# A change to a kernel

A Trainium2 kernel in Tile. Each change is traced through the code before it is run; then its result is given, and at the end why.

## The inputs

From the reference program:

~~~python
D_MODEL = 1024
BATCH = 1
SEQ = 1024
DEPTH = 2
N_POOL_LAYERS = DEPTH // 2
N_ATTN_LAYERS = DEPTH - N_POOL_LAYERS
POOL_WINDOWS = (2, 4, 8, 16)
N_POOL_GROUPS = len(POOL_WINDOWS)
POOL_GROUP_DIM = D_MODEL // N_POOL_GROUPS
BRANCHES = ((128, 1), (512, 4), (2048, 16))
N_BRANCHES = len(BRANCHES)
HEAD_DIM = 64
N_HEADS = D_MODEL // HEAD_DIM
D_ATTN = N_HEADS * HEAD_DIM
ATTN_BLOCK = 128
D_FF = 2816
CONV_WIDTH = 3
EPS = 1e-6
ADA_SCALE = 0.5
kernel_name = "yoco_pool_dilated_alibi_hybrid"
_drawn_inputs = setup_inputs
def setup_inputs(seed: int = 0) -> dict:
    key = jax.random.key(seed)
    ks = jax.random.split(key, 24)
    def nrm(k, shape, scale):
        return jax.random.normal(k, shape, jnp.float32) * scale
    D, F, G = D_MODEL, D_FF, N_BRANCHES
    return {
        "x": nrm(ks[0], (BATCH, SEQ, D), 1.0),
        "c": nrm(ks[1], (BATCH, D), 1.0),
        "ada_w": nrm(ks[2], (DEPTH, D, 6 * D), ADA_SCALE * D ** -0.5),
        "ada_b": nrm(ks[3], (DEPTH, 6 * D), 0.02),
        "norm1_g": 1.0 + nrm(ks[4], (DEPTH, D), 0.05),
        "norm2_g": 1.0 + nrm(ks[5], (DEPTH, D), 0.05),
        "pool_w_in": nrm(ks[6], (N_POOL_LAYERS, D, D), D ** -0.5),
        "pool_w_grp": nrm(ks[7], (N_POOL_LAYERS, N_POOL_GROUPS, POOL_GROUP_DIM, POOL_GROUP_DIM), POOL_GROUP_DIM ** -0.5),
        "pool_scale": 1.0 + nrm(ks[8], (N_POOL_LAYERS, D), 0.1),
        "pool_w_out": nrm(ks[9], (N_POOL_LAYERS, D, D), D ** -0.5),
        "kv_norm_g": 1.0 + nrm(ks[10], (D,), 0.05),
        "kv_ada_w": nrm(ks[11], (D, 2 * D), ADA_SCALE * D ** -0.5),
        "kv_ada_b": nrm(ks[12], (2 * D,), 0.02),
        "w_kv": nrm(ks[13], (D, 2 * G * D_ATTN), D ** -0.5),
        "attn_w_q": nrm(ks[14], (N_ATTN_LAYERS, D, G * D_ATTN), D ** -0.5),
        "attn_w_o": nrm(ks[15], (N_ATTN_LAYERS, D_ATTN, D), D_ATTN ** -0.5),
        "ffn_w_up": nrm(ks[16], (DEPTH, D, 2 * F), D ** -0.5),
        "ffn_conv_w": nrm(ks[17], (DEPTH, CONV_WIDTH, F), CONV_WIDTH ** -0.5),
        "ffn_conv_b": nrm(ks[18], (DEPTH, F), 0.02),
        "ffn_w_down": nrm(ks[19], (DEPTH, F, D), F ** -0.5),
        "final_g": 1.0 + nrm(ks[20], (D,), 0.05),
    }
def setup_inputs(seed=0):
    import zlib
    import numpy as np
    out = dict(_drawn_inputs(seed))
    spreads = {}
    factors = {'norm1_g': 3.693, 'norm2_g': 2.726, 'kv_norm_g': 6.883, 'kv_ada_b': 8.0, 'ffn_conv_b': 8.0}
    for name, (base, spread) in spreads.items():
        noise = np.random.default_rng([zlib.crc32(name.encode()), seed]).standard_normal(out[name].shape)
        drawn = base * np.exp(spread * noise) if base else spread * noise
        out[name] = __import__('jax').numpy.asarray(drawn.astype(out[name].dtype))
    for name, factor in factors.items():
        out[name] = (out[name] * factor).astype(out[name].dtype)
    return out
~~~

## The kernel

This version passes the check below. Parts that the changes do not touch are left out, as marked.

~~~python
import math
from contextlib import ExitStack
import concourse.bass as bass
import concourse.tile as tile
from concourse import mybir
from concourse.masks import make_identity
from concourse._compat import with_exitstack
F32 = mybir.dt.float32
F32R = mybir.dt.float32r
AF = mybir.ActivationFunctionType
ALU = mybir.AluOpType
PSUM = bass.MemoryType.PSUM
DRAM = bass.MemoryType.DRAM
D = 1024
S = 1024
KT = 8
# ... lines 17 to 26 left out
KQ = 4
# ... lines 28 to 47 left out
def trunk(ctx, tc, xT, prm, cvec, ada_w, ada_t, pw_in, pgrp, pw_out, wk, wv, wq, wo, wup, wdn, out):
    nc = tc.nc
    slopes = _slopes(3 * NH)
    cp = ctx.enter_context(tc.tile_pool(name="const", bufs=1))
    big = ctx.enter_context(tc.tile_pool(name="big", bufs=1))
    wp = ctx.enter_context(tc.tile_pool(name="wp", bufs=1))
    dp = ctx.enter_context(tc.tile_pool(name="dram", bufs=1, space=DRAM))
    psB_cm = tc.tile_pool(name="psB", bufs=2, space=PSUM)
    psB = psB_cm.__enter__()
    P = cp.tile([128, NPRM], F32, name="P")
# ... lines 58 to 61 left out
    ident = cp.tile([128, 128], F32, name="ident")
    make_identity(nc, ident)
    ones = cp.tile([128, 128], F32, name="ones")
    nc.gpsimd.memset(ones, 1.0)
    uid = [0]
    def nm(s):
        uid[0] += 1
        return f"{s}_{uid[0]}"
    Q = [f"q{i}" for i in range(16)]
    XT, HT = Q[0:4], [Q[4 + 2 * i:6 + 2 * i] for i in range(4)]
    DT = [Q[12:14], Q[14:16]]
    class Rows:
        def __init__(self, tags, dt, name):
            self.t = [big.tile([128, 2, 1024], dt, tag=t, name=nm(name)) for t in tags]
        def __getitem__(self, r):
            return self.t[r // 2][:, r % 2, :]
    def wload(src):
        raw = wp.tile([128, 1024], F32, tag="wraw", bufs=3, name=nm("wraw"))
        nc.sync.dma_start(raw, src)
        return raw
    def split(raw, hi, lo):
        nc.scalar.activation(hi, raw, AF.Copy)
        nc.vector.tensor_tensor(lo, raw, hi.bitcast(F32), op=ALU.subtract)
    def wprep(src, raw=None):
        raw = wload(src) if raw is None else raw
        hi = wp.tile([128, 1024], F32R, tag="whi", bufs=5, name=nm("whi"))
        lo = wp.tile([128, 1024], F32R, tag="wlo", bufs=5, name=nm("wlo"))
        split(raw, hi, lo)
        return hi, lo
    def xtiles(tags):
        return [big.tile([128, 2, 1024], F32, tag=t, name=nm("x")) for t in tags]
# ... lines 93 to 101 left out
    class Hid:
        def __init__(self, tags):
            self.t = [big.tile([128, 4, 512], F32R, tag=t, name=nm("h")) for t in tags]
        def g(self, c, part, kt):
            return self.t[4 * c + 2 * part + kt // 4][:, kt % 4, :]
    class Ops:
        NT = {"T1": 0, "T4": 1, "T2": 2, "T3": 3}
# ... lines 109 to 112 left out
        def sums(self, j):
            assert j == len(self.t)
            self.t.append([big.tile([128, 4, 512], F32R, tag=v, name=nm("ht")) for v in self.tags[j]])
            return self.t[j]
        def g(self, op, part, j):
            if op in self.NT:
                return self.t[j][part][:, self.NT[op], :]
            i = {"B11": 0, "B21": 1, "B22": 4}[op] + (part if op == "B22" else 2 * part)
            if self.b[i] is None:
                self.b[i] = big.tile([128, 4, 512], F32R, tag=self.btags[i], name=nm("hb"))
            return self.b[i][:, j, :]
    def newton(ps, n):
        vrw = cp.tile([128, 24], F32, tag="nv", bufs=1, name=nm("nv"))
        v, r, w = vrw[:, 0:n], vrw[:, 8:8 + n], vrw[:, 16:16 + n]
        nc.vector.tensor_scalar(v, ps[:, 0:n], 1.0 / D, EPS, op0=ALU.mult, op1=ALU.add)
        nc.scalar.activation(r, v, AF.Sqrt)
        nc.vector.reciprocal(r, r)
        nc.vector.tensor_tensor(w, r, r, op=ALU.mult)
        nc.vector.tensor_tensor(w, w, v, op=ALU.mult)
        nc.vector.tensor_scalar(w, w, -0.5, 1.5, op0=ALU.mult, op1=ALU.add)
        nc.vector.tensor_tensor(r, r, w, op=ALU.mult)
        return r
    class Norm:
        def __init__(self, tp, x, spill=None):
            self.tp, self.x, self.spill = tp, x, spill
            self.acc = [[None, None], [None, None]]
        def add(self, ft, c):
            k = ft % 2
            sq = self.tp.tile([128, 512], F32, tag="t2", name=nm("sq"))
            nc.scalar.activation(sq, xs(self.x, ft, c), AF.Square)
            if self.spill is not None:
                nc.scalar.dma_start(self.spill[128 * ft:128 * ft + 128, 512 * c:512 * c + 512], xs(self.x, ft, c))
            if self.acc[c][k] is None:
# ... lines 146 to 149 left out
        def rstd(self, c):
# ... lines 151 to 156 left out
            dg = self.tp.tile([128, 512], F32, tag="t2", name=nm("ndg"))
            for n in range(4):
                nc.vector.tensor_scalar(dg[:, 128 * n:128 * n + 128], ident, r[:, n:n + 1], None, op0=ALU.mult)
            yield
            ps = nbank("nrs")
            nc.tensor.matmul(ps, ones, dg, start=True, stop=True)
            rs = cp.tile([128, 512], F32, tag="rs", bufs=2, name=nm("rs"))
            nc.scalar.activation(rs, ps, AF.Copy)
            yield rs
        def scaled(self, ft, c, rs, A, pool=False):
            t, a = xs(self.x, ft, c), A[:, ft:ft + 1]
            if pool:
                nc.gpsimd.tensor_tensor(t, t, rs, op=ALU.mult)
                nc.gpsimd.tensor_scalar(t, t, a, None, op0=ALU.mult)
            else:
                nc.vector.scalar_tensor_tensor(t, t, a, rs, op0=ALU.mult, op1=ALU.mult)
            return t
        def parts(self, t, b, hi, lo):
            nc.scalar.activation(hi, t, AF.Identity, bias=b)
            nc.vector.scalar_tensor_tensor(lo, t, b, hi.bitcast(F32), op0=ALU.add, op1=ALU.subtract)
        def apply(self, c, rs, A, B, ops):
            if c == 0:
                for n, ft in enumerate((0, 4, 1, 5, 2, 6, 3, 7)):
                    op = ("B11", "B21")[ft // 4]
                    t = self.scaled(ft, 0, rs, A, pool=n % 2 == 1)
                    self.parts(t, B[:, ft:ft + 1], ops.g(op, 0, ft % 4), ops.g(op, 1, ft % 4))
                    yield
                return
            bd = cp.tile([128, 4], F32, tag="bd", bufs=1, name=nm("bd"))
            nc.vector.tensor_sub(bd, B[:, 4:8], B[:, 0:4])
            for j in range(4):
# ... lines 188 to 190 left out
                b2 = B[:, 4 + j:5 + j]
                hi, lo = ops.sums(j)
                t3 = self.tp.tile([128, 512], F32, tag="t2", name=nm("t3"))
                nc.vector.tensor_sub(t3, t22, t12)
                t2 = self.tp.tile([128, 512], F32, tag="t2", name=nm("t2"))
                nc.vector.tensor_add(t2, t3, t11)
                self.parts(t2, b2, hi[:, 2, :], lo[:, 2, :])
                t14 = self.tp.tile([128, 2, 512], F32, tag="t4", name=nm("t14"))
                nc.vector.tensor_sub(t14[:, 0, :], t12, t11)
                nc.vector.tensor_sub(t14[:, 1, :], t21, t2)
                split(t14, hi[:, 0:2, :], lo[:, 0:2, :])
                self.parts(t3, bd[:, j:j + 1], hi[:, 3, :], lo[:, 3, :])
                self.parts(t22, b2, ops.g("B22", 0, j), ops.g("B22", 1, j))
                yield
    cond = cp.tile([128, 8], F32, name="cond")
    nc.scalar.activation(cond, pc("c", 0, 8), AF.Silu)
    mods = cp.tile([128, 14 * 8], F32, name="mods")
    def mod(i):
        return mods[:, 8 * i:8 * i + 8]
    def ada_src(i):
        return ada_w[:, i * D:(i + 1) * D]
    def ada_bias(i):
        return pc(f"ada_b{i // 6}", (i % 6) * 8, 8) if i < 12 else pc("kv_ada_b", (i - 12) * 8, 8)
    class Ada:
        def __init__(self, i, tp, raws=None, ring=None, pool=False):
            self.i, self.tp, self.raws, self.ring, self.pool = i, tp, raws, ring, pool
            self.n = 1 if ring is None else 2
            self.accs = [tp.tile([128, D // self.n], F32, tag="t4" if ring is None else "t2", name=nm("adacc"))
                         for j in range(self.n)]
        def part(self, k0, k1):
            wd_ = D // self.n
            for kt in range(k0, k1):
                if self.raws is not None:
                    raw = self.raws[kt]
                else:
                    raw = self.tp.tile([128, 1024], F32, tag="t4", name=nm("araw")) if self.ring is None else \
                        self.ring[kt % 4]
                    nc.sync.dma_start(raw, ada_src(self.i)[128 * kt:128 * kt + 128, :])
                for j, acc in enumerate(self.accs):
                    rw = raw[:, wd_ * j:wd_ * j + wd_]
                    if self.pool:
                        nc.scalar.activation(acc if kt == 0 else rw, rw, AF.Copy, scale=cond[:, kt:kt + 1])
                        if kt > 0:
                            nc.gpsimd.tensor_add(acc, acc, rw)
                    elif kt == 0:
                        nc.vector.tensor_scalar(acc, rw, cond[:, 0:1], None, op0=ALU.mult)
                    else:
                        nc.vector.scalar_tensor_tensor(acc, rw, cond[:, kt:kt + 1], acc, op0=ALU.mult, op1=ALU.add)
        def fin(self, ps=None, o=0):
            i = self.i
            ps = psB.tile([128, 512], F32, tag="dn", name=nm("aps")) if ps is None else ps
            n = 8 // self.n
            for m in range(8):
                nc.tensor.matmul(ps[:, o + m:o + m + 1], self.accs[m // n][:, 128 * (m % n):128 * (m % n) + 128],
                                 ones[:, 0:1], start=True, stop=True)
            nc.vector.tensor_add(mod(i), ps[:, o:o + 8], ada_bias(i))
    def ada(i, tp, **kw):
        a = Ada(i, tp, **kw)
        a.part(0, KT)
        return a.fin
# ... lines 251 to 264 stand in the diff
                nc.scalar.activation(raw[:, w * k:w * k + w], raw[:, w * k:w * k + w], AF.Copy,
                                     accum_out=q[:, m, k:k + 1])
            yield
        nc.vector.reduce_sum(mod(i), q, axis=mybir.AxisListType.X)
        nc.vector.tensor_add(mod(i), mod(i), ada_bias(i))
        if i in scales:
            scaleg(i, scales[i])
    def scaleg(i, gname):
        nc.vector.scalar_tensor_tensor(mod(i), mod(i), 1.0, pc(gname, 0, 8), op0=ALU.add, op1=ALU.mult)
    def mm3(ps, whi, wlo, hhi, hlo, first, last):
        nc.tensor.matmul(ps, whi, hhi, start=first, stop=False)
        nc.tensor.matmul(ps, whi, hlo, start=False, stop=False)
        nc.tensor.matmul(ps, wlo, hhi, start=False, stop=last)
# ... lines 278 to 284 left out
    def down_pieces(rhs, ws, x, g, chunks=(0, 1), norm=None, out=None, wide=None):
        order = [(m, c) for m in range(8) for c in chunks] if norm is None else \
                [(m, c) for c in chunks for m in range(8)]
        for j, (m, c) in enumerate(order):
            n = len(rhs)
            cs = slice(512 * c, 512 * c + 512)
            if wide is None:
# ... lines 292 to 297 left out
            for i in range(n):
                mm3(ps, ws[i][0][:, ms], ws[i][1][:, ms], rhs[i][0][:, cs], rhs[i][1][:, cs], i == 0, i == n - 1)
            if out is not None:
                out(ps, xs(x, m, c), g[:, m:m + 1])
            elif wide is not None and len(chunks) == 2:
                if c == 1:
                    xf = xrow(x, m)
                    nc.vector.scalar_tensor_tensor(xf, pw, g[:, m:m + 1], xf, op0=ALU.mult, op1=ALU.add)
            else:
                nc.vector.scalar_tensor_tensor(xs(x, m, c), ps, g[:, m:m + 1], xs(x, m, c), op0=ALU.mult, op1=ALU.add)
            if norm is not None:
                norm.add(m, c)
            yield
    def down_last(ga, gb, x, g, norm, done):
        down(*gb, x, g, (0,), norm)
        def steps(c):
            r = norm.rstd(c)
            next(r)
            yield
            yield from done(c, next(r))
# ... lines 318 to 324 left out
    class Pair:
# ... lines 326 to 336 left out
        def begin(self):
            self.raw = wload(self.srca)
            hi, lo = wprep(None, self.raw)
            self.x, self.w = bank("pX"), bank("pW")
            self.product(self.x, (hi[:, 0:512], lo[:, 0:512]), "B11", True, True)
            self.product(self.w, (hi[:, 512:1024], lo[:, 512:1024]), "B21", True, True)
        def ahead(self, to, scale=1.0):
            self.kept = to
            hi, lo = wprep(self.srca)
            x = bank("pX")
            t = self.tp.tile([128, 1024], F32, tag="t4", name=nm("ah"))
            self.product(x, (hi[:, 0:512], lo[:, 0:512]), "B11", True, True)
            nc.scalar.activation(t[:, 0:512], x, AF.Copy, scale=scale)
            self.product(x, (hi[:, 512:1024], lo[:, 512:1024]), "B21", False, True)
            nc.scalar.activation(t[:, 512:1024], x, AF.Copy, scale=scale)
            nc.scalar.dma_start(to, t)
        def rest(self, evac):
            ah = self.kept is not None
            p1 = None
            if ah:
                self.raw = wload(self.srca)
                self.x, self.w = bank("pX"), None
                p1 = self.tp.tile([128, 512], F32, tag="t2", name=nm("p1"))
# ... lines 360 to 362 left out
            a = self.raw
# ... lines 364 to 377 left out
            split(a22, *w22)
# ... lines 379 to 382 left out
            self.product(x, half(w21, 0), "T2", ah, True)
            evac(6, x, w, y, p1)
            self.product(y, half(w21, 1), "T1", True, True)
            evac(5, x, w, y, p1)
            self.product(x, half(w34, 0), "T3", False, True)
            evac(7, x, w, y, p1)
            self.product(y, half(w34, 1), "B22", False, True)
            evac(3, x, w, y, p1)
            self.product(x, w22, "T4", False, True)
# ... lines 392 to 394 left out
    class Ffn:
# ... lines 396 to 398 left out
        def gate(self, i):
            at = big.tile([128, 2, 1024], F32, tag=self.slots["x"][2 + i % 2], name=nm("at"))
            a, t = at[:, 0, :], at[:, 1, :]
            v = self.tp.tile([128, 512], F32, tag="t2", name=nm("v1"))
            cw, cb = self.cw, self.cb
            def act(c):
                lo, hi = 512 * c, 512 * c + 512
                nc.scalar.activation(t[:, lo:hi], a[:, lo:hi], AF.Identity, bias=pc(cb, i), scale=pc(cw, 44 + i))
                for d in (1, 2):
                    o = d if c == 0 else 0
                    nc.vector.scalar_tensor_tensor(t[:, lo + o:hi], a[:, lo + o - d:hi - d], pc(cw, 22 * (2 - d) + i),
                                                   t[:, lo + o:hi], op0=ALU.mult, op1=ALU.add)
                nc.scalar.activation(t[:, lo:hi], t[:, lo:hi], AF.Silu)
            def evac(n, x, w, y, p1):
                if n == 1:
                    if p1 is not None:
                        nc.sync.dma_start(a[:, 0:512], ed[self.l, i][:, 512:1024])
                    else:
                        nc.scalar.activation(a[:, 0:512], x, AF.Copy)
                        nc.vector.tensor_tensor(a[:, 0:512], w, a[:, 0:512], op=ALU.add)
                    act(0)
                elif n in (6, 5):
                    o, ps = (a[:, 512:1024], x) if n == 6 else (v, y)
                    if p1 is not None:
                        nc.vector.tensor_tensor(o, ps, p1, op=ALU.add)
                    else:
                        nc.scalar.activation(o, ps, AF.Copy)
                elif n == 7:
                    nc.vector.tensor_tensor(v, x, v, op=ALU.add)
                elif n == 3:
                    nc.vector.tensor_tensor(a[:, 512:1024], y, a[:, 512:1024], op=ALU.add)
                    act(1)
                else:
                    if p1 is not None:
                        nc.vector.tensor_tensor(p1, x, p1, op=ALU.add)
                        x = p1
                    nc.vector.tensor_tensor(t[:, 0:512], x, t[:, 0:512], op=ALU.mult)
                    nc.vector.tensor_tensor(t[:, 512:1024], t[:, 512:1024], v, op=ALU.mult)
                    nc.gpsimd.dma_start(self.gd[i], t)
            return evac
        def up(self, late, bg={}, aw=None):
# ... lines 440 to 446 left out
            for i, p in enumerate(ps):
                p.rest(self.gate(i))
                if i in bg:
                    ada_steps(aw, bg[i])
        def down(self, norm, done, aw=None):
# ... lines 452 to 457 left out
            for n, tags in enumerate(sets):
                rhs, ws = [], []
                for tag in tags:
                    sl = big.tile([128, 2, 1024], F32R, tag=tag, name=nm("slab"))
                    split(wload(self.gd[i]), sl[:, 0, :], sl[:, 1, :])
                    rhs.append((sl[:, 0, :], sl[:, 1, :]))
                    ws.append(wprep(wdn[l][128 * i:128 * i + 128, :]))
                    i += 1
                if n < len(sets) - 1:
                    for m, _ in enumerate(down_pieces(rhs, ws, x, mod(6 * l + 5))):
                        if aw is not None and m < 6:
                            ada_steps(aw, 1)
            if aw is not None:
                ada_steps(aw, 99)
            return x, down_last(([], []), (rhs, ws), x, mod(6 * l + 5), norm, done)
    def temps_u():
        st = ExitStack()
        pools = {}
        for tag, bufs in (("s", 2), ("t4", 3), ("t2", 5), ("h5", 1), ("l5", 1)):
            pools[tag] = st.enter_context(tc.tile_pool(name="tu" + tag, bufs=bufs, reuse_waits="tile"))
        class TP:
            def tile(self, shape, dt, tag, name, bufs=None):
                return pools[tag].tile(shape, dt, tag=tag, name=name)
        return st, TP()
    wpd = dp.tile([D, D], F32, name="wpd")
# ... lines 483 to 498 left out
    def temps(name):
        class TP:
            def __init__(self, p4, p2):
                self.p4, self.p2 = p4, p2
            def tile(self, shape, dt, tag, name, bufs=None):
                return (self.p4 if tag == "t4" else self.p2).tile(shape, dt, tag=tag, name=name)
# ... lines 505 to 508 left out
    st0, tp = temps("ta")
# ... lines 510 to 513 left out
        gt[g] = tp.tile([128, 2, 256], F32, tag="t2", name=nm("gt"))
# ... lines 515 to 529 left out
    def fold_scale(g):
        for kt in (2 * g, 2 * g + 1):
            nc.vector.tensor_scalar(wrow(kt), wrow(kt), pc("pscale", kt), None, op0=ALU.mult)
# ... lines 533 to 542 left out
    def fold_out(g, pss):
        for ck in range(2):
            nc.scalar.activation(wrow(2 * g + ck), pss[ck], AF.Copy)
    def wscaled():
        hi = wp.tile([128, 1024], F32R, tag="whi", bufs=5, name=nm("whi"))
        lo = wp.tile([128, 1024], F32R, tag="wlo", bufs=5, name=nm("wlo"))
        return hi, lo
    def wscale(raw, hi, lo, kts=range(KT)):
        for kt in kts:
            k = slice(128 * kt, 128 * kt + 128)
            nc.scalar.activation(hi[:, k], raw[:, k], AF.Copy, scale=mod(1)[:, kt:kt + 1])
        for kt in kts:
            k = slice(128 * kt, 128 * kt + 128)
            nc.vector.scalar_tensor_tensor(lo[:, k], raw[:, k], mod(1)[:, kt:kt + 1], hi[:, k].bitcast(F32),
                                           op0=ALU.mult, op1=ALU.subtract)
    bw = cp.tile([128, 8], F32, name="bw")
    def wshift(raw, m, ps, i):
        for kt in range(KT):
            k = slice(128 * kt, 128 * kt + 128)
            nc.scalar.activation(raw[:, k], raw[:, k], AF.Copy, scale=mod(0)[:, kt:kt + 1])
        for n in (512, 256, 128):
            (nc.gpsimd if m in SHIFT_POOL else nc.vector).tensor_add(raw[:, 0:n], raw[:, 0:n], raw[:, n:2 * n])
        nc.tensor.matmul(ps[:, i:i + 1], raw[:, 0:128], ones[:, 0:1], start=True, stop=True)
        nc.vector.tensor_copy(bw[:, m:m + 1], ps[:, i:i + 1])
    us = {}
    def u_out(m, c, ps):
        if m not in us:
            us[m] = tp.tile([128, 1040], F32, tag="t4", name=nm("u"))
            nc.gpsimd.memset(us[m][:, 0:16], 0.0)
        nc.vector.tensor_tensor(us[m][:, 16 + 512 * c:528 + 512 * c], ps[:, 512 * c:512 * c + 512], rs[c], op=ALU.mult)
    with tc.manual_schedule(engines={nc.vector.engine, nc.tensor.engine, nc.sync.engine, nc.scalar.engine}):
# ... lines 574 to 585 left out
        fin1 = ada(1, tp, raws=[avs[kt // 4][kt % 4] for kt in range(KT)])
# ... lines 587 to 589 left out
        scaleg(1, "n1_0")
        h = Hid(Q[4:12])
        ups0 = [psA.tile([128, 1024], F32, tag="up", bufs=3, name=nm("ups")) for j in range(2)]
        acc = [None, None]
        for ft in range(KT):
            for r, w in zip(w0, w0s):
                wscale(r, *w, (ft,))
            for c in range(2):
                split(xs(x, ft, c), h.g(c, 0, ft), h.g(c, 1, ft))
            if ft == 0:
                fold_out(2, f2)
            sq = tp.tile([128, 1024], F32, tag="t4", name=nm("sq0"))
# ... lines 602 to 605 left out
            else:
                nc.gpsimd.tensor_tensor(sq, xf, xf, op=ALU.mult)
            if acc[k] is None:
# ... lines 609 to 627 left out
        dg = tp.tile([128, 1024], F32, tag="t4", name=nm("ndg"))
        for n in range(8):
            nc.vector.tensor_scalar(dg[:, 128 * n:128 * n + 128], ident, r[:, n:n + 1], None, op0=ALU.mult)
        ada0.part(4, KT)
        wscale(r3[1], *w3s[1])
        rs = [tp.tile([128, 512], F32, tag="t2", name=nm("rs0")) for c in range(2)]
        for c in range(2):
            rp = psB.tile([128, 512], F32, tag="dn", name=nm("rp"))
            nc.tensor.matmul(rp, ones, dg[:, 512 * c:512 * c + 512], start=True, stop=True)
            nc.scalar.activation(rs[c], rp, AF.Copy)
# ... lines 638 to 641 left out
    inv = cp.tile([128, 16], F32, name="inv")
    for t in range(16):
        nc.gpsimd.memset(inv[:, t:t + 1], 1.0 / (t + 1))
    xd = [dp.tile([D, S], F32, name=f"xd{i}") for i in range(3)]
    gd = [dp.tile([NF, 128, S], F32, name=f"gd{i}") for i in range(2)]
    SL0 = {"x": XT, "b": Q[4:10], "t": Q[10:16]}
    nrm0 = Norm(tp, x, xd[0])
    def done0(c, r):
        if c == 0:
# ... lines 651 to 653 left out
            scaleg(4, "n2_0")
        yield from nrm0.apply(c, r, mod(4), mod(3), hs1)
    def u_prep(g, raws):
        for j in range(2):
            nc.sync.dma_start(raws[j], pw_in[2 * g + j])
        ws = [wscaled() for j in range(2)]
        for j in range(2):
            wscale(raws[j], *ws[j])
        return ws
    def u_shift(g, raws):
        ps = psB.tile([128, 512], F32, tag="dn", name=nm("bps"))
        for j in range(2):
            wshift(raws[j], 2 * g + j, ps, j)
    def u_mm(g, ws):
        for j in range(2):
            ps = psA.tile([128, 1024], F32, tag="up", bufs=3, name=nm("ups"))
            for c in range(2):
                proj_chunk(ps[:, 512 * c:512 * c + 512], ws[j], h, c)
            for c in range(2):
                u_out(2 * g + j, c, ps)
    def pool_chunk(m, c, hi, lo, eng):
# ... lines 675 to 681 left out
            s2 = tp.tile([128, 528], F32, tag="t2", name=nm("s"))
# ... lines 683 to 686 left out
        t = tp.tile([128, 512], F32, tag="t2", name=nm("pl"))
        nc.vector.scalar_tensor_tensor(t, s[:, 16:], 1.0 / wnd, uc, op0=ALU.mult, op1=ALU.subtract)
        if c == 0:
            fx = cp.tile([128, 16], F32, tag="fx", bufs=1, name=nm("fx"))
            nc.vector.tensor_tensor(fx[:, :wnd], s[:, 16:16 + wnd], inv[:, :wnd], op=ALU.mult)
            nc.vector.tensor_sub(t[:, :wnd], fx[:, :wnd], u[:, 16:16 + wnd])
        split(t, hi[:, a:a + 512], lo[:, a:a + 512])
# ... lines 694 to 714 left out
    r0 = [wp.tile([128, 1024], F32, tag="wraw", bufs=3, name=nm("r0")) for j in range(2)]
    w0s = u_prep(0, r0)
    u_shift(0, r0)
    down(d1, wd1, x, mod(2))
# ... lines 719 to 722 left out
    down(d3, wd3, x, mod(2), wide=psA)
# ... lines 724 to 726 left out
    down(d2, wd2, x, mod(2), (0,), wide=psA)
    prev, pend = (d2, wd2), (d0, wdown(0))
    hs1 = Ops(SL0["b"], SL0["t"], XT)
    late = down_last(prev, pend, x, mod(2), nrm0, done0)
# ... lines 731 to 733 left out
    psU_cm = banks_u()
    st0, tp = temps_u()
    nrm0.tp = tp
    qd = dp.tile([24, 128, S], F32, name="qd")
    vd = dp.tile([S, 3 * D], F32, name="vd")
    od = dp.tile([NPAIR, 128, S], F32, name="od")
    sd = dp.tile([NPAIR, 3, 32, 128], F32, name="sd")
    cd = dp.tile([NPAIR, 3, 2, S], F32, name="cd")
    nrm = Norm(tp, None, xd[1])
    hs2 = Ops(SL0["b"], SL0["t"], XT)
    rms = [None, None]
    def done1(c, r):
# ... lines 746 to 761 stand in the diff
    f0 = Ffn(0, tp, hs1, SL0, xd[0], gd[0])
    aw = ada_run((5, 6, 7, 12, 13), "s")
    f0.up(late, {i: 1 for i in range(8, 18)}, aw)
    x, late = f0.down(nrm, done1, aw)
    def perm_view(ap, g, c=None):
        d = DILS[g]
        v = ap.rearrange("p (r j) -> p j r", r=d)
        if c is not None:
            n = 512 // d
            v = v[:, n * c:n * c + n, :]
        return v
    def nat_view(ap, g):
        return ap.rearrange("p (j r) -> p j r", r=DILS[g])
    def q_out(i):
        g = i // 4
        qt = [tp.tile([128, 1024], F32, tag="t4", name=nm("qt")) for _ in range(2)]
        def half(name):
            return tp.tile([128, 512], F32, tag="t2", name=nm(name))
        def put(n, c, ps, t):
            o, v = perm_view(qt[n], g, c), nat_view(ps, g)
            if t is None:
                nc.scalar.activation(o, v, AF.Copy, scale=0.125)
            else:
                nc.vector.scalar_tensor_tensor(o, v, 0.125, nat_view(t, g), op0=ALU.mult, op1=ALU.add)
        kept = {}
        def evac(n, x, w, y, p1):
            if n == 1 and p1 is not None:
                c11 = half("qc")
                nc.sync.dma_start(c11, ed[2, i][:, 512:1024])
                nc.scalar.activation(perm_view(qt[0], g, 0), nat_view(c11, g), AF.Copy)
            elif n in (1, 6, 5):
                kept[n] = half("qh")
                ps = y if n == 5 else x
                if p1 is not None:
                    nc.vector.scalar_tensor_tensor(kept[n], ps, 0.125, p1, op0=ALU.mult, op1=ALU.add)
                else:
                    nc.scalar.activation(kept[n], ps, AF.Copy, scale=0.125)
                if n == 1:
                    put(0, 0, w, kept[1])
            elif n == 7:
                put(1, 1, x, kept[5])
            elif n == 3:
# ... lines 804 to 809 left out
    hxd = dp.tile([KT, 128, 512], F32, name="hxd")
    td = {t: dp.tile([4, 128, 512], F32, name="t" + t) for t in ("T1", "T2", "T3", "T4")}
    hb12 = []
    def values(ops, bd):
        B = mod(12)
        NG = 3
        raws = {}
        def rawt(tag):
            if tag == "wraw":
                return wp.tile([128, 1024], F32, tag="wraw", bufs=3, name=nm("wraw"))
            return tp.tile([128, 1024], F32, tag="w4", name=nm("wraw"))
        def load(t, g, blk, kh, jh):
            nc.sync.dma_start(t, wv[g, blk, kh, jh])
            return t
# ... lines 824 to 831 stand in the diff
        def sums(g):
            r = raws[g]
            for jh in range(2):
                a11, a12, a21, a22 = (r[n][jh] for n in ("A11", "A12", "A21", "A22"))
                nc.vector.tensor_add(a22, a21, a22)
                nc.vector.tensor_sub(a21, a11, a21)
                nc.vector.tensor_sub(a11, a22, a11)
            r["S2"], r["S1"], r["S3"] = r["A11"], r["A22"], r["A21"]
        def sums4(g):
            r = raws[g]
            for jh in range(2):
                nc.vector.tensor_sub(r["A12"][jh], r["A12"][jh], r["S2"][jh])
            r["S4"] = r["A12"]
        def reload(g):
            if g < NG - 1:
                q = big.tile([128, 2, 1024], F32, tag=Q[2], name=nm("a22"))
                ts = [q[:, jh, :] for jh in range(2)]
            else:
                ts = [rawt("wraw") for jh in range(2)]
            raws[g]["A22"] = [load(ts[jh], g, 1, 1, jh) for jh in range(2)]
        def prep(g, n):
            return [wprep(None, raws[g][n][jh]) for jh in range(2)]
        def half(name):
            return tp.tile([128, 512], F32, tag="t2", name=nm(name))
        def raw(src):
# ... lines 857 to 871 stand in the diff
            nrm.parts(t, B[:, j:j + 1], hb12[0][:, j, :], hb12[1][:, j, :])
        def product(ps, w, op, t, start, stop):
            ts = slice(128 * t, 128 * t + 128)
            for j in range(4):
                hh, hl = ops.g(op, 0, j)[:, ts], ops.g(op, 1, j)[:, ts]
                wh, wl = (w[j // 2][i][:, 512 * (j % 2):512 * (j % 2) + 512] for i in range(2))
                kw = {"skip_group_check": True}
                nc.tensor.matmul(ps, hh, wh, start=start and j == 0, stop=False, **kw)
                nc.tensor.matmul(ps, hh, wl, start=False, stop=False, **kw)
# ... lines 881 to 918 stand in the diff
            for t in range(4):
                if i == 0:
                    X[t] = bank("vX")
                elif i in (1, 3):
                    Y[t] = bank("vY")
                x, y = X[t], Y.get(t)
                ps = y if i in (1, 3, 5) else x
                product(ps, ws[n], op, t, i in (0, 1, 3), True)
                if i == 0:
                    o[t] = half("vo")
                    nc.scalar.activation(o[t], x, AF.Copy)
                elif i == 1:
                    nc.vector.tensor_tensor(o[t], y, o[t], op=ALU.add)
                    store(o[t], g, 0, t, 0)
                elif i == 2:
                    u[t] = half("vu")
                    nc.scalar.activation(u[t], x, AF.Copy)
                elif i == 3:
                    v[t] = half("vv")
                    nc.scalar.activation(v[t], y, AF.Copy)
                elif i == 4:
                    nc.vector.tensor_tensor(v[t], x, v[t], op=ALU.add)
                    store(v[t], g, 1, t, 1)
                elif i == 5:
                    nc.vector.tensor_tensor(u[t], y, u[t], op=ALU.add)
                    store(u[t], g, 1, t, 0)
                else:
# ... lines 946 to 953 stand in the diff
            for c, v in enumerate((u, t)):
                nc.sync.dma_start(v, xd[1][128 * ft:128 * ft + 128, 512 * c:512 * c + 512])
                nc.vector.scalar_tensor_tensor(v, v, mod(13)[:, ft:ft + 1], rms[c], op0=ALU.mult, op1=ALU.mult)
            nc.scalar.dma_start(hxd[ft], t)
    def kv_sums(j, hx):
        t12, t22 = (tp.tile([128, 512], F32, tag="t2", name=nm("hxt")) for _ in range(2))
        nc.sync.dma_start(t12, hxd[j])
        nc.sync.dma_start(t22, hxd[j + 4])
        nc.vector.tensor_sub(t22, t22, t12)
        nc.scalar.dma_start(td["T3"][j], t22)
        nc.vector.tensor_sub(t12, t12, hx[0][:, j, :])
        nc.scalar.dma_start(td["T1"][j], t12)
        t2, t4 = (tp.tile([128, 512], F32, tag="t2", name=nm("hxt")) for _ in range(2))
        nc.vector.tensor_add(t2, t22, hx[0][:, j, :])
        nc.scalar.dma_start(td["T2"][j], t2)
        nc.vector.tensor_sub(t4, hx[1][:, j, :], t2)
        nc.scalar.dma_start(td["T4"][j], t4)
    if True:
# ... lines 972 to 978 left out
        for i, p in enumerate(ps_):
            if i == 3:
                hx = [big.tile([128, 4, 512], F32, tag=t, name=nm("hx")) for t in Q[2:4]]
# ... lines 982 to 984 left out
        hv = Ops(SL0["b"], SL0["t"], XT)
        B = mod(12)
        for ft in range(KT):
            op = ("B11", "B21")[ft // 4]
            nrm.parts(hx[ft // 4][:, ft % 4, :], B[:, ft:ft + 1], hv.g(op, 0, ft % 4), hv.g(op, 1, ft % 4))
        bd = cp.tile([128, 4], F32, tag="bd", bufs=1, name=nm("bd"))
        nc.vector.tensor_sub(bd, B[:, 4:8], B[:, 0:4])
        st0.close()
        st0 = ExitStack()
        vp = {t: st0.enter_context(tc.tile_pool(name="tv" + t, bufs=n, reuse_waits="tile"))
              for t, n in (("w4", 3), ("t2", 9), ("t4", 1))}
        class TV:
# ... lines 997 to 1003 stand in the diff
    psB = psB_cm.__enter__()
    bank_of[0] = lambda name: psB.tile([128, 512], F32, tag="dn", name=nm(name))
    with ExitStack() as st:
        psS = st.enter_context(tc.tile_pool(name="psS", bufs=2, space=PSUM, reuse_waits="tile"))
        tp = st.enter_context(tc.tile_pool(name="t4", bufs=1, reuse_waits="tile"))
        T = tp.tile([128, 256], F32, name="T")
        T2 = tp.tile([128, 128], F32, name="T2")
        Ti = tp.tile([128, 256], mybir.dt.int32, tag="ss", bufs=4, name="Ti")
        nc.gpsimd.iota(Ti, pattern=[[-1, 256]], base=128, channel_multiplier=1)
        nc.gpsimd.tensor_copy(T, Ti)
        nc.gpsimd.affine_select(out=T, in_=T, pattern=[[-1, 256]], compare_op=ALU.is_ge, fill=BIG, base=128,
                                channel_multiplier=1)
        nc.gpsimd.affine_select(out=T, in_=T, pattern=[[1, 256]], compare_op=ALU.is_ge, fill=BIG, base=0,
                                channel_multiplier=-1)
        nc.gpsimd.tensor_copy(T2, T[:, 128:256])
        nc.gpsimd.affine_select(out=T2[:, 0:64], in_=T2[:, 0:64], pattern=[[0, 64]], compare_op=ALU.is_ge, fill=BIG,
                                base=63, channel_multiplier=-1)
        class HK:
            def g(self, c, part, kt):
                if c == 1 and kt < 4:
                    return hb12[part][:, kt, :]
                return hv.g((("B11", "B21"), (None, "B22"))[c][kt // 4], part, kt % 4)
        hk = HK()
        kslab = Rows(Q[0:2], F32, "kslab")
        qslab = Rows(Q[10:12], F32, "qslab")
        vslab = Rows(Q[12:14], F32, "vslab")
        oslab = Rows(Q[14:16], F32, "oslab")
# ... lines 1031 to 1033 left out
        def load_qv(u):
            p, g, vv = kv_src(u)
            nc.sync.dma_start(qslab[u % 3], qd[8 * g + p])
            src = vd[:, D * g + 128 * p:D * g + 128 * p + 128]
            if g == 0:
                nc.sync.dma_start(vv, src.rearrange("(n i) c -> i n c", i=128))
            elif g == 1:
# ... lines 1041 to 1051 left out
        OT = (Q[2:4], Q[4:6])
        def o_prep(j):
            slab = Rows(OT[j % 2], F32R, "oslab2")
            ws = []
            for i in range(2):
                split(wload(od[2 * j + i]), slab[2 * i], slab[2 * i + 1])
                ws.append(wprep(wo[256 * j + 128 * i:256 * j + 128 * i + 128, :]))
            wos_[j] = ([(slab[0], slab[1]), (slab[2], slab[3])], ws)
        xo = []
        def o_out(ps, xm, g):
            if tail[0]:
                t = tp.tile([128, 512], F32, tag="ss", bufs=4, name=nm("ot"))
                nc.scalar.activation(t, ps, AF.Copy, scale=g)
                nc.gpsimd.tensor_add(xm, xm, t)
            else:
                nc.vector.scalar_tensor_tensor(xm, ps, g, xm, op0=ALU.mult, op1=ALU.add)
        def pieces():
            ws = {}
            def prep(u):
                if u < NU and u not in ws:
                    ws[u] = wprep(wk[8 * (u % 3) + u // 3])
            seq = [(u, c) for u in range(NU - 3) for c in range(2)]
            seq += [(u, c) for c in range(2) for u in range(NU - 3, NU)]
            for u, c in seq:
                while u - 4 >= cur[0]:
                    yield
                prep(u)
                prep(u + 1)
                ps = bank("kps")
                for kt in range(KT):
                    k = slice(128 * kt, 128 * kt + 128)
                    mm3(ps, ws[u][0][:, k], ws[u][1][:, k], hk.g(c, 0, kt), hk.g(c, 1, kt),
                        kt == 0, kt == KT - 1)
                    if kt == KT - 1:
                        g = u % 3
                        nc.scalar.activation(perm_view(kslab[u % 4], g, c), nat_view(ps, g), AF.Copy)
                        if c == 1:
                            kdone[u] = True
                            ws.pop(u)
                    if kt % 2 == 1:
                        yield
                if (u, c) == (NU - 1, 0):
                    o_prep(0)
            xo.extend(xload(Q[6:10], xd[1]))
            for j in range(3):
                if j < 2:
                    o_prep(j + 1)
                yield from down_pieces(*wos_[j], xo, mod(8), (0, 1) if j < 2 else (0,), out=o_out)
# ... lines 1100 to 1111 left out
        class Unit:
            def __init__(self, u):
# ... lines 1114 to 1120 left out
                for hh in range(2):
                    sl = slopes[NH * self.g + 2 * self.p + hh] * DILS[self.g]
                    bias = tp.tile([128, 256], F32, tag="bias", bufs=4, name=nm("bias"))
                    if self.g == 2:
                        nc.gpsimd.tensor_scalar(bias[:, :128], T2, -sl, 0.0, op0=ALU.mult, op1=ALU.add)
                    else:
                        nc.gpsimd.tensor_scalar(bias, T, -sl, 0.0, op0=ALU.mult, op1=ALU.add)
                    self.bias.append(bias)
            def scores(self, grp):
# ... lines 1130 to 1138 left out
                for hh in range(2):
                    sc, ss = st[hh]
                    for n, o, w_ in grp:
                        bb = self.bias[hh][:, :128] if self.g == 2 else self.bias[hh][:, 256 - w_:]
                        nc.vector.tensor_tensor_reduce(ss[:, o:o + w_], sc[:, o:o + w_], bb, op0=ALU.add, op1=ALU.max,
                                                       scale=1.0, scalar=-3e38,
                                                       accum_out=stt[:, 8 * hh + n:8 * hh + n + 1])
                    a, b = 8 * hh + grp[0][0], 8 * hh + grp[-1][0] + 1
                    nc.vector.tensor_scalar(ngm[:, a:b], stt[:, a:b], -1.0, None, op0=ALU.mult)
                    for n, o, w_ in grp:
                        i = 8 * hh + n
                        nc.scalar.activation(ss[:, o:o + w_], ss[:, o:o + w_], AF.Exp, bias=ngm[:, i:i + 1],
                                             accum_out=stt[:, 16 + i:17 + i])
# ... lines 1152 to 1163 left out
            def values(self, grp, pts):
                for n, o, w_ in grp:
                    nb = w_ // 128
                    for j in range(nb):
                        for hh in range(2):
                            hs = slice(64 * hh, 64 * hh + 64)
                            nc.tensor.matmul(self.pv[hs, 128 * n:128 * n + 128], self.vv[:, n + 1 - nb + j, hs],
                                             pts[hh][:, o + 128 * j:o + 128 * j + 128], start=j == 0, stop=j == nb - 1)
            def end(self):
                u, g, p = self.u, self.g, self.p
                nc.scalar.activation(nat_view(oslab[u % 4], g), perm_view(self.pv, g), AF.Copy)
# ... lines 1175 to 1179 left out
        def combine(p):
            last = p == NPAIR - 1
            dq = nc.sync if last else nc.gpsimd
# ... lines 1183 to 1185 left out
            dq.dma_start(Rn[:, 0, :].rearrange("a (x i) -> a x i", x=4),
                         sd[p, 0].rearrange("(x n) i -> x (n i)", x=4).rearrange("x (a i) -> a x i", a=16))
            for g in (1, 2):
                dq.dma_start(R[:, g - 1, :].rearrange("a (x i) -> a x i", i=64 // DILS[g]),
# ... lines 1190 to 1201 left out
            nc.vector.tensor_tensor(z, e, Rn[:, :, 128:256], op=ALU.mult)
# ... lines 1203 to 1205 left out
            for g in range(3):
                nc.vector.tensor_tensor(z[:, g, :], e[:, g, :], M, op=ALU.mult)
            dq.dma_start(cd[p].rearrange("g h (a i) -> a (g h) i", a=16), z.rearrange("a g (h i) -> a (g h) i", h=2))
            o = [oslab[(3 * p + g) % 4] for g in range(3)]
            for g in range(3):
                cb = (qslab, vslab)[(3 * p + g) % 2][3] if g < 2 or not last else kslab[0]
                for hh in range(2):
                    dq.dma_start(cb[64 * hh:64 * hh + 64], cd[p, g, hh, :].partition_broadcast(64))
                nc.vector.tensor_tensor(o[g], o[g], cb, op=ALU.mult)
# ... lines 1215 to 1219 left out
        with tc.manual_schedule(engines={nc.tensor.engine}):
# ... lines 1221 to 1230 left out
            def finish(pr):
                unit, grp, pts = pr
                unit.values(grp, pts)
# ... lines 1234 to 1236 left out
            for i, (u, grp) in enumerate(steps):
# ... lines 1238 to 1243 left out
                if prev2 is not None:
# ... lines 1245 to 1249 left out
                if prev is not None:
# ... lines 1251 to 1264 left out
    st0, tp = temps_u()
    SL1 = {"x": Q[6:10], "b": (Q[0], Q[1], Q[10], Q[11], Q[12], Q[13]), "t": (Q[14], Q[15]) + tuple(Q[2:6])}
    nrm = Norm(tp, x, xd[2])
    hs3 = Ops(SL1["b"], SL1["t"], SL1["x"])
    def done2(c, r):
        yield from nrm.apply(c, r, mod(10), mod(9), hs3)
    slab = Rows(OT[1], F32R, "oslab2")
    ws = []
    for i in range(2):
        split(wload(od[6]) if i == 0 else olast, slab[2 * i], slab[2 * i + 1])
        ws.append(wprep(wo[768 + 128 * i:896 + 128 * i, :]))
    late = down_last(wos_[2], ([(slab[0], slab[1]), (slab[2], slab[3])], ws), x, mod(8), nrm, done2)
    nrmf = Norm(tp, None)
    def done3(c, r):
        for ft in range(KT):
            if ft % 2 == 0:
                ot = tp.tile([128, 2, 512], F32, tag="t4", name=nm("ot"))
            t = ot[:, ft % 2, :]
            if ft % 3 == 2:
                nc.gpsimd.tensor_tensor(t, xs(nrmf.x, ft, c), r, op=ALU.mult)
                nc.scalar.activation(t, t, AF.Copy, scale=pc("fin", ft))
            else:
                nc.vector.scalar_tensor_tensor(t, xs(nrmf.x, ft, c), pc("fin", ft), r, op0=ALU.mult, op1=ALU.mult)
# ... lines 1288 to 1341 left out
~~~

## The check

Each version is built for the chip and then run in the instruction-level simulator with its race detector on. The run must end, and the outputs must be finite and agree with the reference within bounds. A version can fail by a data race, a semaphore race, a deadlock, NaN or inf, wrong values, a read of memory that it has not written, or a refusal by the build. The simulator fills memory that was never written with NaN and refuses most reads of bytes that still belong to an earlier tile. Tile gives a tile its slot at its first write; tiles of one tag take their slots in the order in which the code first writes them, while other ready work may be reordered; a deadlock over slots is found when the kernel is built.

## Change 1, to the kernel above

~~~diff
--- before.py
+++ after.py
@@ -251,14 +251,9 @@
     def ada_dot(i, tp, condr, tag):
         q = cp.tile([128, 8, KQ], F32, tag="q", bufs=1, name=nm("q"))
         for m in range(8):
-            if tag in Q:
-                if m % 2 == 0:
-                    rw = big.tile([128, 2, 1024], F32, tag=tag, name=nm("araw"))
-                raw = rw[:, m % 2, :]
-            else:
-                raw = tp.tile([128, 1024], F32, tag=tag, name=nm("araw"))
+            raw = tp.tile([128, 1024], F32, tag=tag, name=nm("araw"))
             o = D * (i - 5) + 128 * m
-            (nc.gpsimd if tag in Q else nc.sync).dma_start(raw, ada_t[o:o + 128, :])
+            nc.sync.dma_start(raw, ada_t[o:o + 128, :])
             nc.gpsimd.tensor_tensor(raw, raw, condr, op=ALU.mult)
             w = D // KQ
             for k in range(KQ):
@@ -746,16 +741,41 @@
         rms[c] = r
         yield from nrm.apply(c, r, mod(7), mod(6), hs2)
     scales = {7: "n1_1", 13: "kvn", 10: "n2_1"}
-    def load_condr(dq):
+    def load_condr():
         t = tp.tile([128, 1024], F32, tag="t4", name="condr")
-        dq.dma_start(t, cvec[0, :].partition_broadcast(128))
+        nc.sync.dma_start(t, cvec[0, :].partition_broadcast(128))
         nc.scalar.activation(t, t, AF.Silu)
         return t
     def ada_run(ids, tag):
-        condr = load_condr(nc.gpsimd if tag in Q else nc.sync)
+        condr = load_condr()
         yield
         for i in ids:
             yield from ada_dot(i, tp, condr, tag)
+    def ada_lagged(ids):
+        condr = tp.tile([128, 1024], F32, tag="t4", name="condr")
+        nc.gpsimd.dma_start(condr, cvec[0, :].partition_broadcast(128))
+        yield
+        nc.scalar.activation(condr, condr, AF.Silu)
+        for i in ids:
+            q = cp.tile([128, 8, KQ], F32, tag="q", bufs=1, name=nm("q"))
+            for m in range(0, 8, 2):
+                rw = big.tile([128, 2, 1024], F32, tag=Q[3], name=nm("araw"))
+                for k in range(2):
+                    o = D * (i - 5) + 128 * (m + k)
+                    nc.gpsimd.dma_start(rw[:, k, :], ada_t[o:o + 128, :])
+                for k in range(2):
+                    nc.gpsimd.tensor_tensor(rw[:, k, :], rw[:, k, :], condr, op=ALU.mult)
+                yield
+                w = D // KQ
+                for k in range(2):
+                    for b in range(KQ):
+                        r = rw[:, k, w * b:w * b + w]
+                        nc.scalar.activation(r, r, AF.Copy, accum_out=q[:, m + k, b:b + 1])
+                yield
+            nc.vector.reduce_sum(mod(i), q, axis=mybir.AxisListType.X)
+            nc.vector.tensor_add(mod(i), mod(i), ada_bias(i))
+            if i in scales:
+                scaleg(i, scales[i])
     def ada_steps(a, n):
         for _ in range(n):
             next(a, None)
@@ -824,8 +844,9 @@
         def load_a(g):
             a = [load(rawt("wraw"), g, 0, 0, jh) for jh in range(2)]
             raws[g] = {"A11": a}
+        def load_12(g):
+            raws[g]["A12"] = [load(rawt("w4"), g, 0, 1, jh) for jh in range(2)]
         def load_b(g):
-            raws[g]["A12"] = [load(rawt("w4"), g, 0, 1, jh) for jh in range(2)]
             raws[g]["A21"] = [load(rawt(("w4", "wraw")[jh]), g, 1, 0, jh) for jh in range(2)]
             q = big.tile([128, 2, 1024], F32, tag=Q[2], name=nm("a22"))
             raws[g]["A22"] = [load(q[:, jh, :], g, 1, 1, jh) for jh in range(2)]
@@ -857,15 +878,16 @@
             t = half("hxl")
             nc.sync.dma_start(t, src)
             return t
-        def form(op):
+        FORM = ("T2", "T1", "T3", "B22", "T4")
+        def form_src(op, j):
+            return hxd[j + 4] if op == "B22" else td[op][j]
+        def form(op, ts):
             for j in range(4):
                 hi, lo = ops.g(op, 0, j), ops.g(op, 1, j)
-                if op == "B22":
-                    nrm.parts(raw(hxd[j + 4]), B[:, 4 + j:5 + j], hi, lo)
-                elif op in ("T1", "T4"):
-                    split(raw(td[op][j]), hi, lo)
+                if op in ("T1", "T4"):
+                    split(ts[j], hi, lo)
                 else:
-                    nrm.parts(raw(td[op][j]), (B[:, 4 + j:5 + j] if op == "T2" else bd[:, j:j + 1]), hi, lo)
+                    nrm.parts(ts[j], bd[:, j:j + 1] if op == "T3" else B[:, 4 + j:5 + j], hi, lo)
         def parts_b12(t, j):
             if j == 0:
                 hb12[:] = [big.tile([128, 4, 512], F32R, tag=q, name=nm("hb")) for q in Q[2:4]]
@@ -881,38 +903,43 @@
                 nc.tensor.matmul(ps, hl, wh, start=False, stop=stop and j == 3, **kw)
         def store(t, g, c, tt, blk):
             r0, c0 = 512 * c + 128 * tt, 1024 * g + 512 * blk
-            nc.scalar.dma_start(vd[r0:r0 + 128, c0:c0 + 512], t)
+            nc.gpsimd.dma_start(vd[r0:r0 + 128, c0:c0 + 512], t)
         SEQ = (("A11", "B11"), ("A12", "B21"), ("S2", "T2"), ("S1", "T1"), ("S3", "T3"), ("S4", "B22"), ("A22", "T4"))
         todo = [(g, i) for g in range(NG) for i in range(7)]
         ws = {}
+        def loads(n):
+            if n < len(todo):
+                g, i = todo[n]
+                f = {0: load_a, 1: load_12, 2: load_b, 6: reload}.get(i)
+                if f is not None:
+                    f(g)
         def ready(n):
-            if n >= len(todo):
-                return
-            g, i = todo[n]
-            if i == 0:
-                load_a(g)
-            elif i == 1:
-                load_b(g)
-            elif i == 2:
-                sums(g)
-            elif i == 6:
-                reload(g)
-            ws[n] = prep(g, SEQ[i][0])
-            if i == 3:
-                sums4(g)
+            if n < len(todo):
+                g, i = todo[n]
+                if i == 2:
+                    sums(g)
+                ws[n] = prep(g, SEQ[i][0])
+                if i == 3:
+                    sums4(g)
         for j in range(4):
             ops.sums(j)
-        aw = ada_run((8, 9, 10, 11), Q[3])
+        aw = ada_lagged((8, 9, 10, 11))
+        loads(0)
+        loads(1)
         ready(0)
-        form("T2")
+        t2s = [raw(td["T2"][j]) for j in range(4)]
+        loads(2)
         X, Y, o, u, v = {}, {}, {}, {}, {}
         for n, (g, i) in enumerate(todo):
+            loads(n + 3)
+            if g == 0 and i < 5:
+                nxt = [raw(form_src(FORM[i + 1], j)) for j in range(4)] if i < 4 else None
             ready(n + 1)
-            if g == 0 and 1 <= i < 5:
-                form((None, "T1", "T3", "B22", "T4")[i])
-            if n >= 4:
-                ada_steps(aw, 4)
+            if g == 0 and i < 5:
+                form(FORM[i], t2s)
+                t2s = nxt
             if (g, i) == (NG - 1, 4):
+                ada_steps(aw, 99)
                 for j in range(4):
                     parts_b12(raw(hxd[j]), j)
             op = SEQ[i][1]
@@ -946,8 +973,9 @@
                     w = half("vw")
                     nc.scalar.activation(w, x, AF.Copy)
                     store(w, g, 0, t, 1)
+                if n >= 1 and t % 2 == 0:
+                    ada_steps(aw, 1)
             ws.pop(n)
-        ada_steps(aw, 99)
     def kv_norm(j, hx):
         for k, ft in enumerate((j, j + 4)):
             u, t = hx[k][:, j, :], tp.tile([128, 512], F32, tag="t2", name=nm("hxt"))
@@ -997,7 +1025,8 @@
             def tile(self, shape, dt, tag, name, bufs=None):
                 return vp[tag].tile(shape, dt, tag=tag, name=name)
         tp = TV()
-        values(hv, bd)
+        with tc.manual_schedule(engines={nc.vector.engine, nc.tensor.engine, nc.sync.engine, nc.scalar.engine}):
+            values(hv, bd)
     psU_cm.__exit__(None, None, None)
     st0.close()
     psB_cm = tc.tile_pool(name="psB2", bufs=2, space=PSUM, reuse_waits="tile")
~~~

### Trace

1. The diff, hunk by hunk.
 - `ada_dot`: the `big`/gpsimd branch goes, leaving `tp` tiles loaded on sync.
 - `load_condr`/`ada_run`: sync only. New `ada_lagged`: `condr` in tag "t4", pair tiles in tag Q[3], gpsimd DMA and multiply, scalar accumulations, and `q` of tag "q" with one slot.
 - `load_12` is split off from `load_b` (tags "w4", "wraw", Q[2]).
 - `form` takes preloaded tiles `ts`. `FORM` and `form_src` are new, and `raw` tiles carry tag "t2".
 - `store` moves from the scalar to the gpsimd queue.
 - The main loop gets `loads(n + 3)`, prefetched `nxt`, `ready(n + 1)`, then `form(FORM[i], t2s)`.
 - One ada step runs at t = 0 and t = 2 from n = 1 on. The final drain moves to (2, 4).
 - `values` runs under `manual_schedule` for vector, tensor, sync and scalar.

2. `ada_dot` is still used by `ada_run((5, 6, 7, 12, 13), "s")`. Tag "s" was never in Q, so sync and `tp.tile` are what that call already had. Nothing changes there.

3. `ada_lagged`: are the data written before use? `condr` is loaded, then passes through Silu, then is multiplied. `q` has 8 × 4 entries; m runs 0, 2, 4, 6 and k runs 0, 1, with b = 0..3, so all 32 are written before `reduce_sum`. The offset D * (i - 5) + 128 * (m + k) matches the old rows. The gpsimd multiply has SBUF operands only, which is legal for it.
 Step count: 1 yield, then 4 ids × 4 pairs × 2 = 32, so 33 yields. Trips n = 1..17 give 34 calls before the drain at n = 18, so the generator is all but exhausted by then. `hb12` takes Q[3] after it.

4. Wraw slots (3). Group g uses A11 twice and A21[1] once. `load_a(1)` is todo 7, called at trip 4. A11(0) is last read by `sums4(0)` in `ready(3)`, at trip 2. The load therefore finds its predecessors read earlier in the code.
 At the end, `reload(2)` is todo 20, called at trip 17; A11(2) is last read in `ready(17)` at trip 16. That also holds.

5. w4 slots (3). `load_12(1)` is todo 8, at trip 5; A12(0) is last read as S4 in `ready(5)`, at trip 4. A21[0](1) is loaded at trip 6, and S3(0) was prepared in `ready(4)`, at trip 3. No cycle.

6. Q[2]. A22(0) is read by `sums` and by S1 in `ready(3)` at trip 2. `reload(0)` comes at trip 3. It is read in `ready(6)` at trip 5, and `load_b(1)` comes at trip 6. `hb12` comes at trip 18, and S1(2) was prepared at trip 16. Each new tile follows the last reader of the former one.

7. whi/wlo have 5 slots each. `ws[n]` and `ws[n+1]` hold 2 each, so 4 are live. `prep` for n + 1 needs two slots while `ws[n]` holds two; the pair of n - 1 was last read by tensor work earlier in the code. This fits.

8. Tag "t2" has 9 slots (`("w4", 3), ("t2", 9), ("t4", 1)`), and `tp = TV()` sends `half` there. Does the prefetch fit? Before the loop T2 takes 4.
 Trip 0: the T1 loads make 8, `form("T2")` frees 4, `o[0..3]` take 4. Live: T1 4, o 4.
 Trip 1: the first T3 load takes slot 9. The other three wait for T1 slots, freed by `form("T1")`. Between them stands only `ready(2)`, whose inputs come from `loads(0)` and `loads(2)`, before the loop. Scalar and vector reach the form without any later sync DMA, so this wait ends. Live: T3 4, o 4. The products of i = 1 then finish `o` and store it.

9. Trip 2: B22 loads take the free slot and those of `o` once the gpsimd stores end. gpsimd is not in the manual set, and the stores need only finished `o`. `form("T3")` frees 4, and `u[t] = half("vu")` takes 4. Live: B22 4, u 4, one free.

10. Trip 3, i = 3: `if i < 4` is true, so `nxt` loads FORM[4] = "T4", four more tiles. T4[0] takes the free slot; T4[1..3] take B22 slots as `form("B22", t2s)` reads them. After that form, live are u 4 and T4 4, with one free slot.
 In the t loop, `v[t] = half("vv")` and `nc.scalar.activation(v[t], y, AF.Copy)`. v[0] takes the ninth slot. v[1] needs a tenth.

11. Can anything free a slot for v[1]? The holders are:
 - u[0..3]: last used at i == 5, trip 5, in `tensor_tensor(u[t], y, u[t])` and its store.
 - v[0]: last used at i == 4, trip 4, after product x of S3.
 - T4[0..3]: read only by `form("T4", t2s)` in trip 4, whose `split` begins with `nc.scalar.activation(hi, raw, AF.Copy)`.
 That scalar read stands behind the v[1] copy in scalar program order, which `manual_schedule` with `nc.scalar.engine` keeps. v[0]'s last update at trip 4 reads S3 products, whose weights come from `ready(4)`, already prepared in trip 3. Could v[0] alone release early? Its vector update at trip 4 stands behind the vector half of `form("T4")`, in vector order; that half reads `hi`, written by the blocked scalar queue. So v[0] is held too.

12. Could T4 take its slots later than v? Tiles of one tag are first written in code order, and the T4 loads stand before the `vv` copies. All four can be placed, as step 10 shows, so they are. Total demand is 4 + 4 + 4 = 12 against 9. The former `form` loaded each raw tile next to its read, so T4 was not resident across trip 3's `v`.

13. Remaining places. `store` on the gpsimd queue is a plain SBUF to DRAM DMA without cast, which is legal. PSUM use per product is unchanged, and the bank pool's count is in a left-out line. The single slot of "q" is read by `reduce_sum` before the next id's scalar writes.

14. Ranking. The slot cycle at g = 0, i = 3, t = 1 is met on every schedule: scalar's v[1] copy waits for a "t2" slot, and every holder's release lies behind that copy. Nothing else found fails earlier. The forecast is a deadlock over slots, found when the kernel is built.

Verdict before the run: it deadlocks (chance of passing: 4 in 100).

### Result

The version deadlocked.

~~~text
DeadlockException: Deadlock detected!
Tile x_2482_15708 (needed by I-15712, InstDMACopy from kernel.py::100) is waiting for a slot of tag 'q6' of pool 'big' (bufs=1); all of that tag's slots are held by hb_1327_8886.
Tile x_2483_15709 (needed by I-15714, InstDMACopy from kernel.py::100) is waiting for a slot of tag 'q7' of pool 'big' (bufs=1); all of that tag's slots are held by hb_1329_8896.
Tile qslab_1582_10757 (needed by I-10765, InstDMACopy from kernel.py::1065) is waiting for a slot of tag 'q10' of pool 'big' (bufs=1); all of that tag's slots are held by ht_1331_8923.
Tile qslab_1583_10758 (needed by I-11036, InstDMACopy from kernel.py::1065) is waiting for a slot of tag 'q11' of pool 'big' (bufs=1); all of that tag's slots are held by ht_1332_8924.
Tile x_2484_15710 (needed by I-15716, InstDMACopy from kernel.py::100) is waiting for a slot of tag 'q8' of pool 'big' (bufs=1); all of that tag's slots are held by hb_1406_9259.
Tile x_2485_15711 (needed by I-15718, InstDMACopy from kernel.py::100) is waiting for a slot of tag 'q9' of pool 'big' (bufs=1); all of that tag's slots are held by hb_1407_9260.
Tile wraw_1425_9433 (needed by I-9434, InstDMACopy from kernel.py::842) is waiting for a slot of tag 'w4' of pool 'tvw4' (bufs=3); all of that tag's slots are held by wraw_1341_8935, wraw_1342_8937, wraw_1424_9431.
Tile vv_1411_9305 (needed by I-9306, InstActivation from kernel.py::965) is waiting for a slot of tag 't2' of pool 'tvt2' (bufs=9); all of that tag's slots are held by hxl_1398_9243, hxl_1399_9245, hxl_1400_9247, hxl_1401_9249, vu_1392_9183, vu_1393_9205, vu_1394_9219, vu_1396_9238, vv_1409_9282.
Tile araw_1423_9412 (needed by I-9413, InstDMACopy from kernel.py::765) is waiting for a slot of tag 'q3' of pool 'big' (bufs=1); all of that tag's slots are held by araw_1414_9322.
If the tiles on a line above must be live at the same time, raise bufs= for their tag or give some of them another tag.
[cut]
~~~

## Trying a fix

Steps 10 to 12 found it: `vv_1411` lacks a "t2" slot while four `hxl` tiles (T4), four `vu` tiles and `vv_1409` hold all 9. A repair must load T4 after the `vv` copies and form it before trip 6; trip 5 still permits prefetching.

~~~diff
--- before.py
+++ after.py
@@ -879,5 +879,5 @@
             nc.sync.dma_start(t, src)
             return t
-        FORM = ("T2", "T1", "T3", "B22", "T4")
+        FORM = ("T2", "T1", "T3", "B22", None, "T4")
         def form_src(op, j):
             return hxd[j + 4] if op == "B22" else td[op][j]
@@ -934,8 +934,9 @@
             loads(n + 3)
             if g == 0 and i < 5:
-                nxt = [raw(form_src(FORM[i + 1], j)) for j in range(4)] if i < 4 else None
+                nxt = [raw(form_src(FORM[i + 1], j)) for j in range(4)] if FORM[i + 1] else None
             ready(n + 1)
-            if g == 0 and i < 5:
-                form(FORM[i], t2s)
+            if g == 0 and i < 6:
+                if FORM[i]:
+                    form(FORM[i], t2s)
                 t2s = nxt
             if (g, i) == (NG - 1, 4):
~~~

Trip 3 now holds four `u` and four `v`, 8 of 9. Trip 4 loads T4[0] into the ninth slot; the others wait for the `v` stores, which need no later sync load. T4 is formed at trip 5 and multiplied at trip 6. The A12 loads of group 1 now queue behind those waits, yet find A12 of group 0 already split. The remaining risk is a slot or bank cycle through left-out lines that the first deadlock hid. Chance of passing: 84 in 100.

The patched version passed the check.

The run confirms that T4 loaded at trip 4 and formed at trip 5 ends the slot cycle; it was not run on a chip. The patch cures the fault for the check and keeps the prefetch, but gives up T4's earlier load and form. "A repair must load T4 after the `vv` copies" is too strong: raw tiles under a tag other than "t2" could load earlier, if space allows.

## Why change 1 failed

The rule, from the message and the notes on slots: a tile waits at its first write until a slot of its tag is released, and the engines under `manual_schedule` keep code order, so a release that stands behind the waiting write cannot come. Before the change, `form` loaded each raw tile next to its read, so the `T4` tiles were not resident across the `v` copies, and `values` had no manual schedule.

On a chip. The build stops while the instructions are being ordered, so no program exists and nothing reaches a chip.

The trace in hindsight. Steps 10 and 11 decided it, and they hold. The result settles step 12 as well: all four `T4` tiles did get slots before `v[1]`. Recounted, the 33 yields against 34 calls of step 3 and the trips of steps 4 and 6 hold: `todo` 7 is loaded at trip 4 and `todo` 20 at trip 17. Only "all but exhausted" in step 3 is inexact: the 34th call runs past the last yield and ends the generator, so the drain at n = 18 has nothing left to do. Step 13 left the PSUM pool's count to a left-out line, and the first result could not test it; the patched version passed with those allocations unchanged. No second fault showed.

To carry over. When loads are moved a trip ahead under a fixed engine order, count the tag's live tiles in each trip with the prefetched ones included, and check, for each write that needs a slot, that some holder's last use does not stand behind that write, either on the same engine or through another engine that waits for it.
